# A change to a kernel

A Trainium2 kernel in raw Bass. Each change is traced through the code before it is run; then its result is given, and at the end why.

## The inputs

From the reference program:

~~~python
D_MODEL = 1024
BATCH = 1
SEQ = 1024
DEPTH = 1
CHUNK = 64
CONV_CH = D_MODEL // 2
CONV_WIDTH = 31
RET_HEADS = 8
RET_DV = (D_MODEL // 2) // RET_HEADS
RET_DK = RET_DV // 2
D_MIX = CONV_CH + RET_HEADS * RET_DV
N_MEM = 256
XATTN_HEADS = 4
XATTN_HEAD_DIM = D_MODEL // XATTN_HEADS
D_FF = 4 * D_MODEL
ROPE_BASE = 10000.0
EPS = 1e-6
IN_SPLITS = (CONV_CH, CONV_CH, RET_HEADS * RET_DK, RET_HEADS * RET_DK, RET_HEADS * RET_DV, RET_HEADS * RET_DV)
D_IN = sum(IN_SPLITS)
GRID_W = 64
CTX_LEN = 256
N_HEADS = 8
N_KV_HEADS = 2
HEAD_DIM = 64
GQA_GROUP = N_HEADS // N_KV_HEADS
ATT_WIDTH = N_HEADS * HEAD_DIM
KV_WIDTH = N_KV_HEADS * HEAD_DIM
CONV_WIDTH_2 = D_MODEL - ATT_WIDTH
CONV_GROUPS = 8
CONV_K = 3
WINDOW = 128
BLOCK = 128
ROPE_THETA = 10000.0
N_EXPERTS = 16
EC_CAPACITY_FACTOR = 2
D_EXPERT = 1024
IN_WIDTH = ATT_WIDTH + 2 * KV_WIDTH + 3 * CONV_WIDTH_2
_drawn_inputs = setup_inputs
def setup_inputs(seed=0):
    out = dict(first_inputs(seed))
    for name, value in second_inputs(seed + 1).items():
        if name != "x":
            out[name + "_2"] = value
    return out
def setup_inputs(seed=0):
    import zlib
    import numpy as np
    out = dict(_drawn_inputs(seed))
    spreads = {}
    factors = {'norm_mix_w': 2.868,
     'conv_b': 3.204,
     'conv_ln_w': 5.297,
     'conv_ln_b': 6.616,
     'ret_gn_w': 6.232,
     'norm_xattn_w': 8.0,
     'norm_mem_w': 8.0,
     'norm_mlp_w': 3.073,
     'ctx_2': 3.867,
     'b_ada_2': 4.615,
     'sink_2': 8.0,
     'g_ffn_2': 3.066}
    for name, (base, spread) in spreads.items():
        noise = np.random.default_rng([zlib.crc32(name.encode()), seed]).standard_normal(out[name].shape)
        drawn = base * np.exp(spread * noise) if base else spread * noise
        out[name] = __import__('jax').numpy.asarray(drawn.astype(out[name].dtype))
    for name, factor in factors.items():
        out[name] = (out[name] * factor).astype(out[name].dtype)
    return out
~~~

## The kernel

This version passes the check below. Parts that the changes do not touch are left out, as marked.

~~~python
from contextlib import ExitStack
import numpy as np
import concourse.bass as bass
from concourse import mybir
from concourse.alu_op_type import AluOpType as ALU
ACT = mybir.ActivationFunctionType
F32 = mybir.dt.float32
F32R = mybir.dt.float32r
BF16 = mybir.dt.bfloat16
I32 = mybir.dt.int32
U32 = mybir.dt.uint32
AX = mybir.AxisListType.X
P = 128
S = 1024
D = 1024
NT = S // P
KT = D // P
# ... lines 18 to 30 left out
NE, CAP = 16, 128
# ... lines 32 to 48 left out
def shape_constants():
# ... lines 50 to 56 left out
    tok = np.arange(S)
# ... lines 58 to 67 left out
    for h in range(HR):
        m = g[h] ** np.abs(i[:, None] - i[None, :]) * ((i[:, None] // 64) <= (i[None, :] // 64))
        r[:, RM + h * P:RM + (h + 1) * P] = m * scale
        rows = slice(32 * (h % 4), 32 * (h % 4) + 32)
# ... lines 72 to 77 left out
def build(nc, x, mem, positions, norm_mix_w, w_in, conv_w, conv_b, conv_ln_w, conv_ln_b, ret_gn_w, w_out,
# ... lines 79 to 81 left out
    mod_d = nc.dram_tensor("mod_rows", (2, 6 * D), F32, kind="Internal").ap()
    xsave_d = nc.dram_tensor("x_between_blocks", (S, D), F32, kind="Internal").ap()
    h2_d = nc.dram_tensor("expert_tokens", (S, D), F32, kind="Internal").ap()
    acc_d = nc.dram_tensor("expert_sums", (S, D), F32, kind="Internal").ap()
    BASE = 16512
    K = 1024
    O_RAW, O_WH, O_WL = BASE, BASE + 16 * K, BASE + 32 * K
    O_AH, O_AL = BASE + 48 * K, BASE + 80 * K
    O_R = BASE + 112 * K
    O_S = O_R + 80 * K + 512
    O_T = O_S + 7 * K + 256
    def at(name, shape, dt, off):
        return nc.alloc_sbuf_tensor_at(name, shape, dt, offset=off)
    raw = at("w_raw", [P, 2, 4, 512], F32, O_RAW)
    WH = at("w_hi", [P, 8, 512], F32R, O_WH)
    WL = at("w_lo", [P, 8, 512], F32R, O_WL)
    AH = at("act_hi", [P, 8, S], F32R, O_AH)
    AL = at("act_lo", [P, 8, S], F32R, O_AL)
    X = at("x_tokens", [P, NT, D], F32, O_R + 48 * K + 512)
    XN = at("x_normed", [P, 2, D], F32, O_R + 32 * K + 512)
    GAIN = at("gain_row", [P, D], F32, O_R + 40 * K + 512)
    SHIFT = at("shift_row", [P, D], F32, O_R + 44 * K + 512)
    o = O_S
    CST = at("consts_sb", [P, CPERS], F32, o); o += CPERS * 4
    SS = at("sum_squares", [P, 64], F32, o); o += 256
# ... lines 107 to 120 left out
    U = at("conv_in", [P, 4, S + PADT], F32, O_R)
    YC = at("conv_out", [P, 4, S], F32, O_R + 16 * K + 512)
# ... lines 123 to 160 left out
    MX = at("mem_rows", [P, 2, D], F32, O_T)
    CTH = at("ctx_hi", [P, 8, CTX], F32R, O_R)
    CTL = at("ctx_lo", [P, 8, CTX], F32R, O_R + 8 * K)
    CX = at("ctx_rows", [P, 2, D], F32, O_R + 16 * K + 512)
# ... lines 165 to 168 left out
    VX = at("x_v", [P, 2, D], F32, O_R + 40 * K + 512)
# ... lines 170 to 177 left out
    GF = at("gain_row_final", [P, D], F32, O_T + 4 * K)
    JUNK = at("squares_row", [P, D], F32, O_T)
    GC = at("ctx_gain_row", [P, D], F32, O_R + 24 * K + 512)
    SHC = at("ctx_shift_row", [P, D], F32, O_R + 28 * K + 512)
# ... lines 182 to 199 left out
    GT1 = at("gate_row1", [P, D], F32, O_R)
    SCT = at("scale_row", [P, D], F32, O_R + 4 * K)
    T1 = at("gated", [P, 2, 512], F32, O_T)
    HTR = at("router_in_T", [P, 2, 8, P], F32, O_R + 8 * K)
    WR = at("router_w", [P, 8, NE], F32, O_R + 16 * K + 512)
    o = O_R + 17 * K
    RST = at("router_stats", [P, 4, 8], F32, o); o += 128
    REX = at("router_exp", [P, 2, NE], F32, o); o += 128
    AFF = at("affinity", [P, 2, NE], F32, o); o += 128
    AFT = at("affinity_T", [NE, S], F32, o); o += 4096
    TV = at("top_values", [NE, CAP], F32, o); o += 512
    TI = at("top_index", [NE, CAP], U32, o); o += 512
    TIF = at("top_index_f32", [NE, CAP], F32, o); o += 512
    assert o <= O_R + 24 * K
    GV = at("gates", [P, NE], F32, O_R + 23 * K + 512)
    GI = at("token_of_slot", [P, NE], U32, O_R + 23 * K + 576)
    GVC = at("gate_now", [P, 1], F32, O_R + 23 * K + 640)
    EW = [at(f"expert_w{i}", [P, 4, D], F32, O_WH + 16 * K * i) for i in range(6)]
    XS = at("expert_rows", [P, D], F32, O_R + 24 * K)
    XTH = at("expert_rows_T_hi", [P, 8, P], F32R, O_R + 28 * K)
    XTL = at("expert_rows_T_lo", [P, 8, P], F32R, O_T)
    EWH = [at(f"expert_w_hi{i}", [P, 4, D], F32R, a) for i, a in enumerate((O_RAW, O_R + 32 * K + 512, O_R + 64 * K + 512, O_R + 4 * K))]
    EWL = [at(f"expert_w_lo{i}", [P, 4, D], F32R, O_WH + 16 * K * i) for i in range(4)]
    SG = at("expert_silu", [P, D], F32, O_R + 48 * K + 512)
    HE = at("expert_hidden", [P, D], F32, O_R + 52 * K + 512)
# ... lines 225 to 230 stand in the diff
        def sem(name):
            return stack.enter_context(nc.semaphore(name))
        w_raw = [sem("w_raw0"), sem("w_raw1")]
        w_hi, w_ready, w_used = sem("w_hi_made"), sem("w_ready"), sem("w_used")
        acc_ready, acc_act, acc_dve = sem("acc_ready"), sem("acc_free_act"), sem("acc_free_dve")
        nm_sd, nm_xn, nm_tp, nm_hi, nm_lo = (sem(s) for s in ("nm_sd", "nm_xn", "nm_tp", "nm_hi", "nm_lo"))
        nm_sq = sem("nm_sq")
        cst_in, x_in, vec_in, gain_in = sem("cst_in"), [sem(f"x_and_expert_w_in{t}") for t in range(NT)], sem("vec_in"), sem("gain_in")
        dve_link, act_link, pool_link = sem("dve_link"), sem("act_link"), sem("pool_link")
        links = {"dve": 0, "act": 0, "pool": 0}
        def dlink(ins):
            links["dve"] += 1
            ins.then_inc(dve_link, 1)
            nc.vector.wait_ge(dve_link, links["dve"])
# ... lines 245 to 284 left out
        def w_source(b, half):
            def cols(w, lo, n=512):
                return w[:, lo:lo + n].rearrange("(k p) n -> p k n", p=P)[:, 4 * half:4 * half + 4, :], n
            if b < 2:
                return [cols(w_in, CC * a + 256 * b, 256)[0] for a in range(2)], 512
            if b < B_WO:
                return cols(w_in, CC * b)
            if b < B_XQ:
                return cols(w_out, 512 * (b - B_WO))
            if b == B_XQ or b == B_XR:
                return cols(xq_w, 512 * (b == B_XR))
            if b < B_XR:
                return cols(xkv_w, 512 * (b - B_KV))
            if b < B_ML:
                return cols(xo_w, 512 * (b - B_XO))
            if b < B_W2:
                return cols(w_in_2[0], [0, 512, 1280, 1792, 768][b - B_I2], 256 if b == B_I2 + 1 else 512)
            return cols(w_out_2[0], 512 * (b - B_W2))
        def sp_load(b, half, src, width=512, when=None):
            if b >= 1:
                nc.sync.wait_ge(w_ready, 4 * (b - 1) + 2 * (half + 1) if when is None else when + 2 * (half + 1))
            if b < 2:
                for a in range(2):
                    nc.sync.dma_start(raw[:, half, :, 256 * a:256 * (a + 1)], src[a]).then_inc(w_raw[half], 16)
                return
            nc.sync.dma_start(raw[:, half, :, 0:width], src).then_inc(w_raw[half], 16)
# ... lines 311 to 333 left out
        def tok(t):
            return slice(t * P, (t + 1) * P)
# ... lines 336 to 355 left out
        def gemm_features(b, n0, before=None, after=None, off=0):
# ... lines 357 to 371 left out
        def norm_stats(i, src, junk=None):
            if i >= 2:
                nc.scalar.wait_ge(nm_tp, 2 * (i - 1))
            nc.scalar.activation(XN[:, i % 2, :] if junk is None else junk, src, ACT.Square,
                                 accum_out=SS[:, i:i + 1]).then_inc(nm_sq, 1)
            nc.scalar.wait_ge(nm_sq, i + 1)
            nc.scalar.activation(SD[:, i:i + 1], SS[:, i:i + 1], ACT.Sqrt, bias=EPSC[:, 0:1],
                                 scale=1.0 / D).then_inc(nm_sd, 1)
        def norm_rows(i, src, shift=None, gain=GAIN):
            nc.vector.wait_ge(nm_sd, i + 1)
            dlink(nc.vector.reciprocal(RS[:, i:i + 1], SD[:, i:i + 1]))
            r = nc.vector.scalar_tensor_tensor(out=XN[:, i % 2, :], in0=src, scalar=RS[:, i:i + 1], in1=gain[:, :],
                                               op0=ALU.mult, op1=ALU.mult)
            if shift is not None:
                dlink(r)
                r = nc.vector.tensor_tensor(XN[:, i % 2, :], XN[:, i % 2, :], shift[:, :], ALU.add)
# ... lines 388 to 403 left out
                                     ACT.Copy).then_inc(nm_hi, 1)
        def norm_lo(i, hi, dst):
            for hb in range(2):
                q = 2 * i + hb
                nc.vector.wait_ge(nm_hi, q + 1)
                nc.vector.tensor_tensor(dst[:, 4 * hb:4 * hb + 4, :],
                                        BK[4 + q % 4][:, :].rearrange("p (c n) -> p c n", c=4),
                                        hi[:, 4 * hb:4 * hb + 4, :], ALU.subtract).then_inc(nm_lo, 1)
        def a_hi(t):
# ... lines 413 to 422 stand in the diff
        def plain_rows(j, rows):
            nc.vector.wait_ge(pl_sd, j + 1)
            dlink(nc.vector.reciprocal(RS[:, 44 + j:45 + j], SD[:, 44 + j:45 + j]))
            nc.vector.scalar_tensor_tensor(out=rows, in0=rows, scalar=RS[:, 44 + j:45 + j], in1=GF[:, :],
                                           op0=ALU.mult, op1=ALU.mult).then_inc(pl_x, 1)
        def probs_copy(y, copy, eng, done):
            t, h, g = y // 8, y % 8, y // 4
            n = 5 if 0 < t < 7 else 4
            eng.wait_ge(at_t, y + 1)
            if g >= 2:
                eng.wait_ge(at_o, g - 1)
            copy(PT4[:, g % 2, 0:n, h % 4, :], PAIR[2][:, 0:n * P].rearrange("p (n q) -> p n q", n=n)).then_inc(done, 1)
        def residual_act(b, n0, ni, last=True):
            split_hi(b + 1)
            for t in range(NT):
# ... lines 438 to 442 left out
                norm_stats(ni + t, X[:, t, :])
            norm_hi(ni + 7, a_hi(7))
        def residual_dve(b, n0, ni, gain_count, loaded=None):
            for half in range(2):
                if half == 1:
                    nc.vector.wait_ge(gain_in, gain_count)
                for t in range(NT):
# ... lines 450 to 455 left out
                    xs = X[:, t, 512 * half:512 * (half + 1)]
                    nc.vector.tensor_tensor(xs, xs, acc(n), ALU.add).then_inc(acc_dve, 1)
                    if half == 1:
                        if t >= 1:
                            norm_lo(ni + t - 1, a_hi(t - 1), a_lo(t - 1))
                        norm_rows(ni + t, X[:, t, :])
# ... lines 462 to 467 left out
        ADA_COLS = 6 * D // 512
# ... lines 469 to 484 left out
        x2_in = [sem(f"x_again{t}") for t in range(NT)]
# ... lines 486 to 491 left out
        pl_sq, pl_sd, pl_x = sem("final_sum"), sem("final_rms"), sem("final_rows")
# ... lines 493 to 499 left out
        h2_out, x3_out = [sem("h2_out0"), sem("h2_out1")], sem("x3_out")
        x3_new, rt_r, rt_m, rt_e, rt_a, rt_at, rt_ac = (
            sem("router_" + s) for s in ("x", "sum", "max", "exp", "aff", "aff_T", "aff_copied"))
        tk, tk_tp, tk_out = sem("topk"), sem("topk_T"), sem("topk_out")
        ew_in, ew_half = x_in[:6], [sem(f"expert_w_half{i}") for i in range(3)]
        xs_in, y_out, y_free = sem("expert_rows_in"), sem("expert_out_stored"), sem("expert_out_free")
        ex_xl = sem("ex_rows_lo")
        W_SPLIT = 4 * (B_W2 + 2)
        ex_xt, ex_xc, ex_g, ex_sg, ex_u, ex_he, ex_ht, ex_hc, ex_d, ex_y, ex_gv = (
# ... lines 509 to 514 stand in the diff
            sp.dma_start(GAIN[:, :], norm_mix_w.partition_broadcast(P)).then_inc(cst_in, 16)
            for t in range(NT):
                sp.dma_start(X[:, t, :], x[0, tok(t), :]).then_inc(x_in[t], 16)
                if t == 0:
                    sp.dma_start(CST[:, :], consts).then_inc(cst_in, 16)
                if t == 3:
                    for half in range(2):
                        src, w = w_source(0, half)
                        sp_load(0, half, src, w)
            def load_blocks(first, last):
                for b in range(first, last):
                    for half in range(2):
                        src, w = w_source(b, half)
                        sp_load(b, half, src, w)
            load_blocks(1, B_WO)
            load_blocks(B_WO, B_ML)
            def up_piece(f, half):
                return mlp_up_w[:, bass.ds(f * FB, FB)].rearrange("(k p) n -> p k n", p=P)[:, 4 * half:4 * half + 4, :]
            def down_piece(f, half):
                return mlp_down_w[bass.ds(f * FB + 2 * P * half, 2 * P), :].rearrange("(k p) n -> p k n", p=P)
# ... lines 535 to 538 left out
            with sp.Fori(0, NFB - 1) as f:
                for half in range(2):
                    sp.wait_ge(w_ready, f * 8 + 4 * B_ML + 2 * (half + 1))
                    sp.dma_start(two_rows(half), down_piece(f, half)).then_inc(w_raw[half], 16)
                for half in range(2):
                    sp.wait_ge(w_ready, f * 8 + 4 * (B_ML + 1) + 2 * (half + 1))
                    sp.dma_start(raw[:, half, :, :], up_piece(f + 1, half)).then_inc(w_raw[half], 16)
            for half in range(2):
                sp.wait_ge(w_ready, 4 * (B_I2 - 2) + 2 * (half + 1))
                sp.dma_start(two_rows(half), mlp_down_w[(NFB - 1) * FB + 2 * P * half:(NFB - 1) * FB + 2 * P * (half + 1), :]
                             .rearrange("(k p) n -> p k n", p=P)).then_inc(w_raw[half], 16)
            for b in range(B_I2, B_W2 + 2):
                for half in range(2):
                    src, w = w_source(b, half)
                    sp_load(b, half, src, w)
            mats = (w_gate_2, w_up_2, w_down_2)
            frees = (ew_half[0], ex_g, ew_half[1], ex_u, ew_half[2], ex_d)
            def load_expert(e, m, half, when=None):
                slot = 2 * m + half
                if when is not None:
                    sp.wait_ge(frees[slot], when)
                w = mats[m]
                if isinstance(e, int):
                    src = w[0, e, 512 * half:512 * (half + 1), :]
                else:
                    src = w[0, bass.ds(e, 1), 512 * half:512 * (half + 1), :].rearrange("a k n -> (a k) n")
                sp.dma_start(EW[slot][:, :, :], src.rearrange("(k p) n -> p k n", p=P)).then_inc(ew_in[slot], 16)
            sp.wait_ge(acc_ready, T_W2 + 16)
            for m in range(3):
                for half in range(2):
                    load_expert(0, m, half)
            for m in range(2):
                for half in range(2):
                    load_expert(1, m, half, when=1)
            with sp.Fori(2, NE) as e:
                for m in range(2):
                    for half in range(2):
                        load_expert(e, m, half, when=e)
                for half in range(2):
# ... lines 578 to 583 stand in the diff
            def row(dst, src, s):
                nc.gpsimd.dma_start(dst, src.partition_broadcast(dst.shape[0])).then_inc(s, 16)
            pool.memset(EPSC[:, :], EPS).then_inc(pad_done, 1)
            pool.dma_start(C8[0:8, :], c_2[0].rearrange("(k p) -> k p", p=P)).then_inc(vec_in, 16)
            pool.dma_start(C8[8:16, :], c_ctx_2.rearrange("(k p) -> k p", p=P)).then_inc(vec_in, 16)
            pool.dma_start(VEC[0:TAPS, :], conv_w).then_inc(vec_in, 16)
            for n, v in enumerate((conv_b, conv_ln_w, conv_ln_b)):
                pool.dma_start(VEC[TAPS + n:TAPS + n + 1, :], v.rearrange("(a n) -> a n", a=1)).then_inc(vec_in, 16)
            pool.dma_start(VEC[34:37, :], conv_w_2[0]).then_inc(vec_in, 16)
# ... lines 593 to 632 left out
            for t in range(NT):
                pool.dma_start(X[:, t, :], x[0, tok(t), :]).then_inc(x2_in[t], 16)
# ... lines 635 to 646 left out
            def mod_store(f, i):
                pool.wait_ge(mod_made, 2 * (f - 1) + (i + 1))
                pool.sem_inc(pool_link, 1)
                pool.dma_start(mod_d[:, bass.ds(1024 * (f - 1) + 512 * i, 512)], MODB[:, i, :],
                               accum_op=ALU.add).then_inc(mod_out[i], 16)
            def ada_loads(f, first=False):
                for i in range(8):
# ... lines 654 to 658 left out
                    pool.dma_start(ADR[:, i % 2, :, :], w_ada_2[0, P * k:P * (k + 2), bass.ds(1024 * (f - 1) + 512 * (i // 4), 512)]
# ... lines 660 to 670 left out
            row(XN[:, 0, :], mod_d[0, D:2 * D], mod_in)
            row(SHIFT[:, :], mod_d[0, 0:D], mod_in)
# ... lines 673 to 677 left out
            row(SHC[:, :], mod_d[1, 0:D], rows_in)
            for t in range(NT):
                pool.wait_ge(pl_x, t + 1)
                pool.dma_start(xsave_d[tok(t), :], X[:, t, :]).then_inc(x_saved, 16)
            row(RT2[:, :, :].rearrange("p a n -> p (a n)"), mod_d[1, D:2 * D], rows_in)
# ... lines 683 to 689 left out
            row(GT1[:, :], mod_d[0, 2 * D:3 * D], mod_in)
            row(SCT[:, :], mod_d[0, 4 * D:5 * D], mod_in)
            pool.wait_ge(at_lo, 8)
            row(GAIN[:, :], g_ffn_2[0], mod_in)
            row(SHIFT[:, :], mod_d[0, 3 * D:4 * D], mod_in)
            for t in range(NT):
                pool.dma_start(X[:, t, :], xsave_d[tok(t), :]).then_inc(x2_in[t], 16)
            pool.dma_start(WR[:, :, :], w_router_2[0].rearrange("(k p) n -> p k n", p=P)).then_inc(wr_in, 16)
            for t in range(NT):
                pool.wait_ge(x3_new, t + 1)
                pool.dma_start(acc_d[tok(t), :], X[:, t, :]).then_inc(x3_out, 16)
                pool.wait_ge(nm_xn, N_EXP + t + 1)
                pool.dma_start(h2_d[tok(t), :], XN[:, t % 2, :]).then_inc(h2_out[t % 2], 16)
            row(GT2[:, :], mod_d[0, 5 * D:6 * D], gt2_in)
# ... lines 704 to 706 left out
            pool.wait_ge(tk_out, 1)
            row(GF[:, :], g_final_2, gain_in)
            pool.sem_inc(y_free, 1)
            def gather(e):
                pool.indirect_dma_start(XS[:, :], None, h2_d[:, :], bass.IndirectOffsetOnAxis(ap=GI[:, e:e + 1], axis=0)).then_inc(xs_in, 16)
            gather(0)
            for e in range(-2, NE):
                if e < NE - 3:
                    pool.wait_ge(ex_xt, e + 3)
# ... lines 716 to 732 stand in the diff
            act.activation(SD[:, 63:64], EPSC[:, 0:1], ACT.Sqrt)
            for t in range(NT):
                act.wait_ge(x_in[t], 16)
                norm_stats(N_MIX + t, X[:, t, :])
                if t >= 1:
                    norm_hi(N_MIX + t - 1, a_hi(t - 1))
                if t == 3:
                    split_hi(0)
            norm_hi(N_MIX + 7, a_hi(7))
# ... lines 742 to 759 left out
            for t in range(NT):
# ... lines 761 to 763 left out
                for h in range(HR):
                    c = slice(DV * h, DV * (h + 1))
                    i_ = act.activation(V[:, t, c], acc(T_V + t)[:, c], ACT.Copy, accum_out=VS[:, 0, h:h + 1])
                alink(i_)
                alink(act.activation(VS[:, 1, :], VS[:, 0, :], ACT.Copy, scale=-1.0 / DV))
                for h in range(HR):
                    c = slice(DV * h, DV * (h + 1))
# ... lines 771 to 791 left out
            def ln_square(h):
                act.wait_ge(ln_d, h + 1)
                act.activation(half(SQ, h), half(YC, h), ACT.Square).then_inc(ln_sq, 1)
# ... lines 795 to 807 left out
            for t in range(NT):
# ... lines 809 to 815 left out
                act.activation(YSQ[:, :], BK[7][:, :], ACT.Square).then_inc(ret_sq, 1)
# ... lines 817 to 858 left out
            for u in range(16 + 2):
                if u < 16:
# ... lines 861 to 863 left out
                    for h in range(2):
                        i_ = act.activation(PX[:, u % 2, 256 * h:256 * (h + 1)], BK[4 + u % 2][:, 256 * h:256 * (h + 1)], ACT.Exp,
                                            bias=XM[:, u, h:h + 1], scale=XD ** -0.5, accum_out=XL[:, u, h:h + 1])
# ... lines 867 to 911 left out
            for t in range(NT + 2):
                if t < NT:
# ... lines 914 to 916 left out
                    plain_stats(t, X[:, t, :])
                if 1 <= t <= NT:
                    act.wait_ge(pl_x, t)
                    norm_stats(N_B2 + t - 1, X[:, t - 1, :])
# ... lines 921 to 961 left out
            for v in range(64 + 14):
                if 2 <= v <= 65 and v % 2 == 0:
                    probs_copy(v - 2, lambda dst, src: act.activation(dst, src, ACT.Copy), act, at_ca)
                if 1 <= v <= 64:
# ... lines 966 to 971 left out
                    act.activation(P2[:, x % 2, 0:w], PAIR[x % 2][:, 0:w], ACT.Exp, bias=NM2[:, x:x + 1], scale=AD ** -0.5,
                                   accum_out=L2[:, x:x + 1]).then_inc(at_e, 1)
# ... lines 974 to 987 left out
            def router_exp(t):
                act.wait_ge(rt_m, t + 1)
                act.activation(REX[:, t % 2, :], BK[6 + t % 2][:, 0:NE], ACT.Exp, bias=RST[:, 0, t:t + 1],
                               accum_out=RST[:, 1, t:t + 1]).then_inc(rt_e, 1)
            def router_copy(t):
                act.wait_ge(rt_at, t + 1)
                act.activation(AFT[:, tok(t)], BK[6 + t % 2][0:NE, P:2 * P], ACT.Copy).then_inc(rt_ac, 1)
# ... lines 995 to 1002 left out
            for t in range(NT + 4):
                if 1 <= t <= NT:
                    h2_copy(t - 1)
                if t < NT:
# ... lines 1007 to 1011 left out
                    norm_stats(N_EXP + t, X[:, t, :])
# ... lines 1013 to 1016 left out
            def expert_w_hi(slot, e):
                act.wait_ge(ew_in[slot], 16 * e + 32)
                for j in range(2):
                    act.activation(EWH[slot][:, 2 * j:2 * j + 2, :], EW[slot][:, 2 * j:2 * j + 2, :], ACT.Copy).then_inc(w_hi, 1)
            def expert_rows_hi(e):
                act.wait_ge(ex_xt, e + 1)
                act.activation(XTH[:, :, :], PAIR[3][:, :].rearrange("p (c n) -> p c n", c=8), ACT.Copy).then_inc(ex_xc, 1)
# ... lines 1024 to 1032 left out
            def expert_act(e, more=True, first=False):
                act.wait_ge(ex_g, e + 1)
                if not first:
                    act.wait_ge(ex_he, e)
                act.activation(SG[:, :], PAIR[0][:, :], ACT.Silu).then_inc(ex_sg, 1)
                if more:
                    expert_w_hi(0, e + 1)
                    expert_w_hi(1, e + 1)
                    expert_rows_hi(e + 1)
                    expert_w_hi(2, e + 1)
                    expert_w_hi(3, e + 1)
                act.wait_ge(ex_ht, e + 1)
                act.activation(HTE[:, :, :], PAIR[3][:, :].rearrange("p (c n) -> p c n", c=8), ACT.Copy).then_inc(ex_hc, 1)
            expert_act(0, first=True)
            with act.Fori(1, NE - 1) as e:
# ... lines 1048 to 1055 stand in the diff
            for t in range(NT):
                norm_rows(N_MIX + t, X[:, t, :])
                if t >= 1:
                    norm_lo(N_MIX + t - 1, a_hi(t - 1), a_lo(t - 1))
                if t == 3:
                    split_lo(0)
                if t == 5:
                    dve.wait_ge(vec_in, 16 * 9)
                    dve.wait_ge(c_tp, 2)
                    dve.tensor_copy(VT[:, :, :], BK[3][:, 64:212].rearrange("p (c r) -> p c r", c=4)).then_inc(vt_sb, 1)
# ... lines 1066 to 1069 left out
            def angles():
                dlink(dve.tensor_copy(POSF[:, :], POS[:, :]))
                dlink(dve.tensor_tensor(ANG[:, :, :], POSF[:, :].unsqueeze(2).to_broadcast([P, NT, 16]),
# ... lines 1073 to 1077 left out
                for n, (turn, back) in enumerate(((0.25, np.pi / 2), (0.0, 0.0))):
                    a = ANK[:, n, :, :]
                    kk = RT[:, n, 0:128].rearrange("p (t f) -> p t f", t=NT)
                    dlink(dve.tensor_scalar(kk, ANG[:, :, :], float(1 / TWO_PI), float(turn), ALU.mult, ALU.add))
                    dlink(dve.tensor_scalar(kk, kk, MAGIC, None, ALU.add))
                    dlink(dve.tensor_scalar(kk, kk, MAGIC, None, ALU.subtract))
                    dlink(dve.scalar_tensor_tensor(out=a, in0=kk, scalar=-c1, in1=ANG[:, :, :], op0=ALU.mult, op1=ALU.add))
                    dlink(dve.scalar_tensor_tensor(out=a, in0=kk, scalar=-c2, in1=a, op0=ALU.mult, op1=ALU.add))
                    dlink(dve.scalar_tensor_tensor(out=a, in0=kk, scalar=-c3, in1=a, op0=ALU.mult, op1=ALU.add))
                    dlink(dve.tensor_scalar(a, a, float(back), None, ALU.add))
                    dlink(dve.tensor_scalar(kk, a, float(1 / TWO_PI), MAGIC, ALU.mult, ALU.add))
                    dlink(dve.tensor_scalar(kk, kk, MAGIC, None, ALU.subtract))
                    dlink(dve.scalar_tensor_tensor(out=a, in0=kk, scalar=-TWO_PI, in1=a, op0=ALU.mult, op1=ALU.add))
                    dlink(dve.tensor_scalar(a, a, 3.1415925, None, ALU.min))
                    dlink(dve.tensor_scalar(a, a, -3.1415925, None, ALU.max))
# ... lines 1093 to 1104 left out
            def conv_tap(c, halves):
                j = taps_done[c][halves[0]]
                lo, n = 512 * halves[0], 512 * len(halves)
                src, dst = U[:, c, j + lo:j + lo + n], YC[:, c, lo:lo + n]
                w = VT[:, c, j:j + 1]
                if j == 0:
                    i1 = max(i for i, (cc, part, h) in enumerate(CONV_ORDER) if cc == c and part == "a" and h in halves)
                    dve.wait_ge(acc_dve, freed(T_C + i1)[1])
                    i_ = dve.tensor_scalar(dst, src, w, VT[:, c, 31:32], ALU.mult, ALU.add)
                else:
                    dve.wait_ge(conv_n, max(last_tap[c][h] for h in halves))
                    i_ = dve.scalar_tensor_tensor(out=dst, in0=src, scalar=w, in1=dst, op0=ALU.mult, op1=ALU.add)
# ... lines 1117 to 1130 left out
            def rope(t):
# ... lines 1132 to 1141 left out
                dlink(dve.tensor_tensor(tmp[3], ps[:, :, 1, :], co, ALU.mult))
                q = QK[:, t, :].rearrange("p (h a f) -> p h a f", a=2, f=16)
                dve.tensor_tensor(q[:, :, 0, :], tmp[0], tmp[1], ALU.subtract)
                dve.tensor_tensor(q[:, :, 1, :], tmp[2], tmp[3], ALU.add).then_inc(acc_dve, 1)
# ... lines 1146 to 1187 left out
            def ret_state_new(t):
                dve.wait_ge(ret_kv, t + 1)
                dlink(dve.tensor_tensor(TKV[:, :, :], BK[0][:, :].rearrange("p (g n) -> p g n", g=2),
# ... lines 1191 to 1193 left out
                for g in range(2):
                    i_ = dve.scalar_tensor_tensor(out=STATE[:, g, :], in0=STATE[:, g, :], scalar=RGQ[:, g:g + 1],
                                                  in1=TKV[:, g, :], op0=ALU.mult, op1=ALU.add)
                i_.then_inc(ret_state, 1)
            def ret_var_sum(t):
                dve.wait_ge(ret_sq, t + 1)
                dve.tensor_reduce(YST[:, 1, :], YSQ[:, :].rearrange("p (h f) -> p h f", f=DV), AX, ALU.add).then_inc(ret_var, 1)
            def ret_scale(t):
                dve.wait_ge(ret_sd, t + 1)
                dlink(dve.reciprocal(YST[:, 3, :], YST[:, 2, :]))
# ... lines 1204 to 1245 left out
            residual_dve(B_WO, T_WO, N_XAT, 16, x2_in)
# ... lines 1247 to 1253 left out
            for u in range(16 + 3):
                if u < 16:
                    dve.wait_ge(xa_s, u + 1)
                    ps = BK[4 + u % 2].rearrange("p (h n) -> p h n", h=2)
                    dlink(dve.tensor_reduce(XM[:, u, :], ps, AX, ALU.max))
# ... lines 1259 to 1265 left out
                if u < 16:
                    dve.wait_ge(xa_e, u + 1)
                    dlink(dve.reciprocal(XL[:, u, :], XL[:, u, :]))
# ... lines 1269 to 1279 left out
            def ada_piece(f, i, both, first=False):
# ... lines 1281 to 1286 left out
                for k in (kk, kk + 1):
                    for v in vs:
# ... lines 1289 to 1291 left out
                        else:
                            dve.wait_ge(ada_n, done + (len(vs) * (k - 1) + v + 1))
                            ins = dve.scalar_tensor_tensor(out=sums, in0=w, scalar=CS[:, v, k:k + 1], in1=sums,
                                                           op0=ALU.mult, op1=ALU.add)
# ... lines 1296 to 1298 left out
            def mlp_block(f, after=None, both=None, first=False):
# ... lines 1300 to 1309 left out
                for q in range(16):
# ... lines 1311 to 1314 left out
                    xs = X[:, q // 2, 512 * (q % 2):512 * (q % 2 + 1)]
                    dve.tensor_tensor(xs, xs, acc(n), ALU.add).then_inc(acc_dve, 1)
# ... lines 1317 to 1320 left out
            def two_norms(t):
                if t == 0:
                    dve.wait_ge(mod_in, 64)
                    dve.scalar_tensor_tensor(out=GAIN[:, :], in0=XN[:, 0, :], scalar=1.0, in1=GAIN[:, :], op0=ALU.add,
                                             op1=ALU.mult).then_inc(gain_made, 1)
                    dve.wait_ge(gain_made, 1)
                if 1 <= t <= NT:
                    plain_rows(t - 1, X[:, t - 1, :])
                if 2 <= t <= NT + 1:
                    norm_rows(N_B2 + t - 2, X[:, t - 2, :], shift=SHIFT)
# ... lines 1331 to 1343 left out
            dve.scalar_tensor_tensor(out=GC[:, :], in0=RT2[:, :, :].rearrange("p a n -> p (a n)"), scalar=1.0, in1=GC[:, :],
                                     op0=ALU.add, op1=ALU.mult).then_inc(gain_made, 1)
# ... lines 1346 to 1350 left out
            def rotate(src, dst, heads, t):
# ... lines 1352 to 1354 left out
                dve.tensor_tensor(tmp[0], src[:, :, 0, :], co, ALU.mult)
                dve.tensor_tensor(tmp[1], src[:, :, 1, :], si, ALU.mult)
                dve.tensor_tensor(tmp[2], src[:, :, 0, :], si, ALU.mult)
                dlink(dve.tensor_tensor(tmp[3], src[:, :, 1, :], co, ALU.mult))
                dve.tensor_tensor(dst[:, :, 0, :], tmp[0], tmp[1], ALU.subtract)
                return dve.tensor_tensor(dst[:, :, 1, :], tmp[2], tmp[3], ALU.add)
            for r in range(18):
# ... lines 1362 to 1372 left out
                if r < 8:
                    rotate(acc(n).rearrange("p (h a f) -> p h a f", a=2, f=32), q.rearrange("p (h a f) -> p h a f", a=2, f=32),
                           8, r).then_inc(acc_dve, 1)
                    continue
# ... lines 1377 to 1379 left out
                if r < 10:
                    dlink(dve.tensor_copy(q[:, 0:P], acc(n)[:, 0:P]))
                else:
                    dlink(rotate(acc(n)[:, 0:P].rearrange("p (h a f) -> p h a f", a=2, f=32),
# ... lines 1384 to 1397 left out
            for j in range(3):
                for c in range(4):
                    if j == 0:
                        i_ = dve.tensor_scalar(C2[:, c, :], U2[:, c, 0:S], VT[:, c, 34:35], None, ALU.mult)
                    else:
                        dve.wait_ge(c2_n, 4 * (j - 1) + c + 1)
                        i_ = dve.scalar_tensor_tensor(out=C2[:, c, :], in0=U2[:, c, j:j + S], scalar=VT[:, c, 34 + j:35 + j],
                                                      in1=C2[:, c, :], op0=ALU.mult, op1=ALU.add)
# ... lines 1406 to 1417 left out
            for v in range(64 + 15):
                if 2 <= v <= 65 and v % 2 == 1:
                    probs_copy(v - 2, dve.tensor_copy, dve, at_c)
                if v < 64:
# ... lines 1422 to 1424 left out
                    dlink(dve.tensor_reduce(M2[:, v:v + 1], PAIR[v % 2][:, 0:w], AX, ALU.max))
                    dve.tensor_scalar(NM2[:, v:v + 1], M2[:, v:v + 1], -AD ** -0.5, NSINK[:, h:h + 1], ALU.mult,
                                      ALU.min).then_inc(at_m, 1)
                    if h == 7:
                        dve.wait_ge(at_m, v + 1)
                        dve.tensor_tensor(ES2[:, 8 * t:8 * t + 8], NM2[:, 8 * t:8 * t + 8], SINK[:, :], ALU.add).then_inc(at_sx, 1)
                if v >= 9 and (v - 9) % 8 == 0 and v < 64 + 9:
# ... lines 1432 to 1434 left out
                    dlink(dve.tensor_tensor(ls, ls, ES2[:, 8 * t:8 * t + 8], ALU.add))
                    dlink(dve.reciprocal(ls, ls))
# ... lines 1437 to 1451 left out
            dve.scalar_tensor_tensor(out=GAIN[:, :], in0=SCT[:, :], scalar=1.0, in1=GAIN[:, :], op0=ALU.add,
                                     op1=ALU.mult).then_inc(gain_made, 1)
            dve.wait_ge(gain_made, 3)
            def router_max(t):
                dve.wait_ge(rt_r, t + 1)
                dlink(dve.tensor_reduce(RST[:, 2, t:t + 1], BK[6 + t % 2][:, 0:NE], AX, ALU.max))
                dve.tensor_scalar(RST[:, 0, t:t + 1], RST[:, 2, t:t + 1], -1.0, None, ALU.mult).then_inc(rt_m, 1)
            def router_norm(t):
                dve.wait_ge(rt_e, t + 1)
                dlink(dve.reciprocal(RST[:, 3, t:t + 1], RST[:, 1, t:t + 1]))
# ... lines 1462 to 1464 left out
            for half in range(2):
                for t in range(NT + (4 if half else 0)):
                    if t < NT:
# ... lines 1468 to 1470 left out
                        dve.wait_ge(x2_in[t], 32)
                        dve.wait_ge(acc_ready, n + 1)
                        xs = X[:, t, 512 * half:512 * (half + 1)]
# ... lines 1474 to 1476 left out
                        i_ = dve.tensor_tensor(xs, xs, tmp, ALU.add)
                        if half == 1:
                            i_.then_inc(x3_new, 1)
                        else:
                            dlink(i_)
                    if half == 1:
                        if t < NT:
                            norm_rows(N_EXP + t, X[:, t, :], shift=SHIFT)
# ... lines 1485 to 1488 left out
            for r in range(CAP // 8):
                v8 = TV[:, 8 * r:8 * r + 8]
                dlink(dve.max(out=v8, in_=AFT[:, :]))
                indexed = dve.max_index(out=TI[:, 8 * r:8 * r + 8], in_max=v8, in_values=AFT[:, :])
                if r < CAP // 8 - 1:
                    dlink(dve.match_replace(out=AFT[:, :], in_to_replace=v8, in_values=AFT[:, :], imm_value=-1.0))
            dlink(indexed)
            dve.tensor_copy(TIF[:, :], TI[:, :]).then_inc(tk, 1)
            dve.wait_ge(tk_tp, 1)
            dve.tensor_copy(GV[:, :], BK[6][:, 0:NE])
            dve.tensor_copy(GI[:, :], BK[6][:, 64:64 + NE]).then_inc(tk_out, 1)
            dve.wait_ge(tk_out, 1)
            dve.sem_inc(ex_y, 1)
            dve.wait_ge(gt2_in, 16)
            def expert_hidden(e, first=False):
                dve.wait_ge(ex_sg, e + 1)
                dve.wait_ge(ex_u, e + 1)
                if not first:
                    dve.wait_ge(ex_ht, e)
                dve.tensor_tensor(HE[:, :], SG[:, :], PAIR[1][:, :], ALU.mult).then_inc(ex_he, 1)
            def expert_y(e1):
                dve.wait_ge(ex_y, e1)
                dve.tensor_copy(GVC[:, :], GV[:, bass.ds(e1 - 1, 1)] if not isinstance(e1, int) else GV[:, e1 - 1:e1]).then_inc(ex_gv, 1)
                dve.wait_ge(ex_gv, e1)
                dve.wait_ge(ex_d, e1)
                dve.wait_ge(y_free, e1)
                dve.scalar_tensor_tensor(out=YE[:, :], in0=PAIR[2][:, :], scalar=GVC[:, 0:1], in1=GT2[:, :], op0=ALU.mult,
                                         op1=ALU.mult).then_inc(ex_y, 1)
            def expert_w_lo(slot, e):
                for j in range(2):
                    c = slice(2 * j, 2 * j + 2)
                    dve.wait_ge(w_hi, 8 * e + (W_SPLIT + 2 * slot + j + 1))
                    dve.tensor_tensor(EWL[slot][:, c, :], EW[slot][:, c, :], EWH[slot][:, c, :], ALU.subtract).then_inc(w_ready, 1)
            def expert_rows_lo(e):
                dve.wait_ge(ex_xc, e + 1)
                dve.tensor_tensor(XTL[:, :, :], PAIR[3][:, :].rearrange("p (c n) -> p c n", c=8), XTH[:, :, :],
                                  ALU.subtract).then_inc(ex_xl, 1)
            def expert_dve(e, first=False, more=True):
                if more:
                    expert_w_lo(0, e + 1)
                expert_hidden(e, first)
                if more:
                    expert_w_lo(1, e + 1)
                    expert_rows_lo(e + 1)
                    expert_w_lo(2, e + 1)
                    expert_w_lo(3, e + 1)
                if not first:
                    expert_y(e)
            expert_w_lo(0, 0)
            expert_rows_lo(0)
            for slot in range(1, 4):
                expert_w_lo(slot, 0)
# ... lines 1541 to 1551 stand in the diff
            for t in range(4):
                norm_transpose(N_MIX + t)
            pe.wait_ge(vec_in, 16 * 9)
            pe.transpose(BK[2][:, 0:16], C8[:, :], CST[0:16, CI:CI + 16]).then_inc(c_tp, 1)
            for c in range(4):
                m = pe.transpose(BK[3][:, 64 + 37 * c:64 + 37 * (c + 1)], VEC[:, c * P:(c + 1) * P], CST[0:37, CI:CI + 37])
            m.then_inc(c_tp, 1)
            for i, (c, part, h) in enumerate(CONV_ORDER):
                b, n = c // 2, T_C + i
                if i == 0:
# ... lines 1562 to 1816 left out
            for v in range(64 + 11):
                if 2 <= v <= 65:
# ... lines 1819 to 1824 left out
                    for n in range(5 if 0 < y // 8 < 7 else 4):
                        m = pe.transpose(PAIR[2][:, n * P:(n + 1) * P], P2[:, y % 2, n * P:(n + 1) * P], IDN)
                    m.then_inc(at_t, 1)
                if v < 64:
# ... lines 1829 to 1831 left out
                    ps = PAIR[v % 2]
# ... lines 1833 to 1867 left out
            def router(t):
# ... lines 1869 to 1873 left out
                for k in range(8):
                    m = pe.matmul(BK[6 + t % 2][:, 0:NE], HTR[:, t % 2, k, :], WR[:, k, :], start=(k == 0), stop=(k == 7))
                m.then_inc(rt_r, 1)
            def aff_transpose(t):
                pe.wait_ge(rt_a, t + 1)
                pe.transpose(BK[6 + t % 2][0:NE, P:2 * P], AFF[:, t % 2, :], IDN).then_inc(rt_at, 1)
# ... lines 1880 to 1890 left out
            pe.transpose(BK[6][:, 0:NE], TV[:, :], CST[0:NE, CI:CI + NE])
            pe.transpose(BK[6][:, 64:64 + NE], TIF[:, :], CST[0:NE, CI:CI + NE]).then_inc(tk_tp, 1)
            def rows_T(e):
                pe.wait_ge(xs_in, 16 * e + 16)
                for k in range(8):
                    m = pe.transpose(PAIR[3][:, k * P:(k + 1) * P], XS[:, k * P:(k + 1) * P], IDN)
                m.then_inc(ex_xt, 1)
            def product(pair, lhs, slot, e, full, half_done):
                for k in range(8):
                    if k % 4 == 0:
                        pe.wait_ge(ew_in[slot + k // 4], 16 * e + 32)
                    for half in range(2):
                        m = pe.matmul(PAIR[pair][:, 512 * half:512 * (half + 1)], lhs[:, k, :],
                                      EW[slot + k // 4][:, k % 4, 512 * half:512 * (half + 1)], start=(k == 0), stop=(k == 7))
# ... lines 1905 to 1907 left out
            def split_product(pair, slot, e, full, half_done):
                for k in range(8):
                    w = slot + k // 4
                    if k % 2 == 0:
                        pe.wait_ge(w_ready, 8 * e + (W_SPLIT + 2 * slot + k // 2 + 1))
                    for half in range(2):
                        c = slice(512 * half, 512 * (half + 1))
                        m = mm3(PAIR[pair][:, c], XTH[:, k, :], XTL[:, k, :], EWH[w][:, k % 4, c], EWL[w][:, k % 4, c], k == 0, k == 7)
                    if k == 3:
                        m.then_inc(half_done, 1)
                m.then_inc(full, 1)
            def gate_up(e, first=False):
                pe.wait_ge(ex_xl, e + 1)
                if not first:
                    pe.wait_ge(ex_sg, e)
                split_product(0, 0, e, ex_g, ew_half[0])
                if not first:
                    pe.wait_ge(ex_he, e)
                split_product(1, 2, e, ex_u, ew_half[1])
            def down(e1):
                pe.wait_ge(ex_hc, e1)
                pe.wait_ge(ex_y, e1)
                product(2, HTE, 4, e1 - 1, ex_d, ew_half[2])
            def hidden_T(e, copies):
                pe.wait_ge(ex_he, e + 1)
                pe.wait_ge(ex_xl, copies)
                for k in range(8):
                    m = pe.transpose(PAIR[3][:, k * P:(k + 1) * P], HE[:, k * P:(k + 1) * P], IDN)
                m.then_inc(ex_ht, 1)
            pe.wait_ge(tk_out, 1)
            rows_T(0)
            gate_up(0, first=True)
            pe.wait_ge(ex_xl, 1)
            rows_T(1)
            hidden_T(0, 2)
            with pe.Fori(1, NE - 1) as e:
                gate_up(e)
                pe.wait_ge(ex_hc, e)
# ... lines 1946 to 1955 stand in the diff
         "w_router_2", "w_gate_2", "w_up_2", "w_down_2", "g_final_2"]
def kernel(**inputs):
    import concourse.bacc as bacc
    from concourse.bass_utils import run_bass_kernel_spmd
    nc = bacc.Bacc("TRN2", target_bir_lowering=False, num_devices=1)
    arrays, args = {}, {}
    c, r = shape_constants()
    for name, a in [(n, np.ascontiguousarray(inputs[n])) for n in NAMES] + [("consts", c), ("rconsts", r)]:
        arrays["in_" + name] = a
        args[name] = nc.dram_tensor("in_" + name, a.shape, mybir.dt.from_np(a.dtype), kind="ExternalInput").ap()
    out = nc.dram_tensor("out_0", (1, S, D), F32, kind="ExternalOutput").ap()
    build(nc, **args, out=out)
    return run_bass_kernel_spmd(nc, [arrays], core_ids=[0]).results[0]["out_0"]
~~~

## The check

Each version is built for the chip and then run in the instruction-level simulator with its race detector on. The run must end, and the outputs must be finite and agree with the reference within bounds. A version can fail by a data race, a semaphore race, a deadlock, NaN or inf, wrong values, a read of memory that it has not written, or a refusal by the build. The simulator fills memory that was never written with NaN and refuses most reads of bytes that still belong to an earlier tile.

## Change 1, to the kernel above

~~~diff
--- before.py
+++ after.py
@@ -225,6 +225,9 @@
     HTE = at("expert_hidden_T", [P, 8, P], F32, O_R + 56 * K + 512)
     YE = at("expert_out", [P, D], F32, O_R + 60 * K + 512)
     GT2 = at("gate_row2", [P, D], F32, O_R)
+    XB = at("final_rows", [P, NT, D], F32, O_RAW)
+    JB = at("final_squares", [P, D], F32, O_WL)
+    XZ = at("last_rows", [P, D], F32, O_WL + 4 * K)
     PAIR = [nc.alloc_psum_tensor(f"banks{2 * i}{2 * i + 1}", [P, 1024], F32) for i in range(4)]
     BK = [PAIR[i // 2][:, 512 * (i % 2):512 * (i % 2 + 1)] for i in range(8)]
     with ExitStack() as stack:
@@ -413,10 +416,10 @@
             return AH[:, :, tok(t)]
         def a_lo(t):
             return AL[:, :, tok(t)]
-        def plain_stats(j, src):
+        def plain_stats(j, src, junk=JUNK):
             if j >= 1:
                 nc.scalar.wait_ge(pl_sd, j)
-            nc.scalar.activation(JUNK[:, :], src, ACT.Square, accum_out=SS[:, 44 + j:45 + j]).then_inc(pl_sq, 1)
+            nc.scalar.activation(junk[:, :], src, ACT.Square, accum_out=SS[:, 44 + j:45 + j]).then_inc(pl_sq, 1)
             nc.scalar.wait_ge(pl_sq, j + 1)
             nc.scalar.activation(SD[:, 44 + j:45 + j], SS[:, 44 + j:45 + j], ACT.Sqrt, bias=EPSC[:, 0:1],
                                  scale=1.0 / D).then_inc(pl_sd, 1)
@@ -509,6 +512,8 @@
             sem("ex_" + s) for s in ("rows_T", "rows_copied", "gate", "silu", "up", "hidden", "hidden_T", "hidden_copied",
                                      "down", "out", "gate_col"))
         fin_out = sem("final_out")
+        BULK = [x_in[6], x_in[7], x_in[0], x_in[1], x_in[2], x_in[2], x_in[3], x_in[3]]
+        BULK_COUNT = [32, 32, 288, 288, 304, 304, 304, 304]
         block = stack.enter_context(nc.Block())
         @block.sync
         def _(sp):
@@ -578,6 +583,12 @@
                     load_expert(e - 1, 2, half, when=e - 1)
             for half in range(2):
                 load_expert(NE - 1, 2, half, when=NE - 1)
+            sp.wait_ge(y_out, 16 * (NE - 1))
+            for t in range(NT):
+                sp.dma_start(XB[:, t, :], acc_d[tok(t), :]).then_inc(BULK[t], 16)
+            for t in range(NT):
+                sp.wait_ge(pl_x, 8 + t + 1)
+                sp.dma_start(out[0, tok(t), :], XB[:, t, :]).then_inc(fin_out, 16)
             sp.wait_ge(fin_out, 16 * NT)
         @block.gpsimd
         def _(pool):
@@ -716,17 +727,18 @@
                     gather(e + 3)
                 if e < 0:
                     continue
+                if e == NE - 1:
+                    pool.indirect_dma_start(XZ[:, :], None, acc_d[:, :], bass.IndirectOffsetOnAxis(ap=GI[:, e:e + 1], axis=0)).then_inc(xs_in, 16)
+                    continue
                 pool.wait_ge(ex_y, e + 2)
                 pool.indirect_dma_start(acc_d[:, :], bass.IndirectOffsetOnAxis(ap=GI[:, e:e + 1], axis=0), YE[:, :], None,
                                         compute_op=ALU.add).then_inc(y_out, 16)
                 pool.wait_ge(y_out, 16 * e + 16)
                 pool.sem_inc(y_free, 1)
-            for t in range(NT):
-                pool.dma_start(X[:, t, :], acc_d[tok(t), :]).then_inc(x2_in[t], 16)
-            for t in range(NT):
-                pool.wait_ge(pl_x, 8 + t + 1)
-                pool.dma_start(out[0, tok(t), :], X[:, t, :]).then_inc(fin_out, 16)
             pool.wait_ge(fin_out, 16 * NT)
+            pool.wait_ge(pl_x, 8 + NT + 1)
+            pool.indirect_dma_start(out[0], bass.IndirectOffsetOnAxis(ap=GI[:, NE - 1:NE], axis=0), XZ[:, :], None).then_inc(y_out, 16)
+            pool.wait_ge(y_out, 16 * NE)
         @block.scalar
         def _(act):
             act.wait_ge(pad_done, 1)
@@ -1048,8 +1060,10 @@
                 expert_act(e)
             expert_act(NE - 1, more=False)
             for t in range(NT):
-                act.wait_ge(x2_in[t], 48)
-                plain_stats(8 + t, X[:, t, :])
+                act.wait_ge(BULK[t], BULK_COUNT[t])
+                plain_stats(8 + t, XB[:, t, :], JB)
+            act.wait_ge(ex_y, NE + 3)
+            plain_stats(8 + NT, XZ[:, :], JB)
         @block.vector
         def _(dve):
             dve.wait_ge(cst_in, 32)
@@ -1541,11 +1555,22 @@
             expert_dve(0, first=True)
             with dve.Fori(1, NE - 1) as e:
                 expert_dve(e)
-            expert_dve(NE - 1, more=False)
-            expert_y(NE)
+            expert_y(NE - 1)
+            expert_hidden(NE - 1)
+            dve.wait_ge(ex_y, NE)
+            dve.tensor_copy(GVC[:, :], GV[:, NE - 1:NE]).then_inc(ex_gv, 1)
+            dve.wait_ge(ex_gv, NE)
             dve.wait_ge(gain_in, 64)
             for t in range(NT):
-                plain_rows(8 + t, X[:, t, :])
+                plain_rows(8 + t, XB[:, t, :])
+            dve.wait_ge(xs_in, 16 * NE + 16)
+            for half in range(2):
+                cols = slice(512 * half, 512 * (half + 1))
+                dve.wait_ge(ex_d, NE + half)
+                dlink(dve.scalar_tensor_tensor(out=YE[:, cols], in0=PAIR[2][:, cols], scalar=GVC[:, 0:1], in1=GT2[:, cols],
+                                               op0=ALU.mult, op1=ALU.mult))
+                dve.tensor_tensor(XZ[:, cols], XZ[:, cols], YE[:, cols], ALU.add).then_inc(ex_y, 1)
+            plain_rows(8 + NT, XZ[:, :])
         @block.tensor
         def _(pe):
             pe.wait_ge(cst_in, 32)
@@ -1946,10 +1971,22 @@
                 rows_T(e + 1)
                 down(e)
                 hidden_T(e, e + 2)
-            gate_up(NE - 1)
+            pe.wait_ge(ex_xl, NE)
+            pe.wait_ge(ex_sg, NE - 1)
+            split_product(0, 0, NE - 1, ex_g, ew_half[0])
             down(NE - 1)
+            pe.wait_ge(ex_he, NE - 1)
+            split_product(1, 2, NE - 1, ex_u, ew_half[1])
             hidden_T(NE - 1, NE)
-            down(NE)
+            pe.wait_ge(ex_hc, NE)
+            pe.wait_ge(ex_y, NE)
+            for half in range(2):
+                for k in range(8):
+                    if half == 0 and k % 4 == 0:
+                        pe.wait_ge(ew_in[4 + k // 4], 16 * (NE - 1) + 32)
+                    m = pe.matmul(BK[4 + half][:, :], HTE[:, k, :], EW[4 + k // 4][:, k % 4, 512 * half:512 * (half + 1)],
+                                  start=(k == 0), stop=(k == 7))
+                m.then_inc(ex_d, 1)
 NAMES = ["x", "mem", "positions", "norm_mix_w", "w_in", "conv_w", "conv_b", "conv_ln_w", "conv_ln_b", "ret_gn_w", "w_out",
          "norm_xattn_w", "norm_mem_w", "xq_w", "xkv_w", "xo_w", "norm_mlp_w", "mlp_up_w", "mlp_down_w", "norm_f_w",
          "c_2", "ctx_2", "c_ctx_2", "w_ada_2", "b_ada_2", "g_mix_2", "w_in_2", "conv_w_2", "sink_2", "w_out_2", "g_ffn_2",
~~~

### Trace

1. The hunks, in order.
 - New names: XB (32 KiB at O_RAW), JB (4 KiB at O_WL), XZ (4 KiB at O_WL + 4K).
 - `plain_stats` takes a junk buffer.
 - BULK and BULK_COUNT reuse `x_in[6], x_in[7], x_in[0..3]`.
 - SP waits y_out 240, loads acc_d into XB, and stores XB to out on pl_x.
 - Pool turns trip e = 15 into a gather of acc_d rows into XZ, drops the X reload and stores, and ends with a scatter of XZ into out.
 - ACT runs the stats on XB, then waits `ex_y, NE + 3` and does XZ.
 - DVE does expert_y(15), expert_hidden(15), a GVC copy, the XB rows, two half-row adds on ex_y, then the XZ rows.
 - PE runs gate(15), down(15), up(15), hidden_T(15), then the last down by halves into BK[4] and BK[5].

2. Do XB, JB and XZ cover bytes still in use? Relative to BASE, XB is 0 to 32K, which is EWH[0] plus EW[0]/EWL[0]. JB is 32K to 36K and XZ is 36K to 40K, both in EW[1]/EWL[1]. The last reader is the gate product of expert 15, `split_product(0, 0, NE - 1, ex_g, ew_half[0])`. SP starts after y_out 240, the scatter of expert 14, which Pool issued after `ex_y` 16. That increment follows expert_y(15), which waits ex_d 15, incremented by `down(NE - 1)` behind the gate on PE. The Trainium skill (TensorE: Matmul & The Clock Gate) says matmuls start and end in program order, so ex_d 15 implies the gate is finished. The XZ gather comes after `pool.wait_ge(y_out, 16 * e + 16)` with e = 14, the same 240. JB is written by ACT after a BULK wait. All three are ordered.

3. Are the BULK counts exact? `x_in[6]` and `x_in[7]` hold 16 from the first load, so one more DMA makes 32. `x_in[0]` holds 16 + 16·16 = 272 after expert 15, so 288; `x_in[1]` likewise. `x_in[2]` and `x_in[3]` each take two DMAs, 272 + 32 = 304, and both tiles wait for the full 304. The Trainium skill (DMA: Bandwidth & Descriptors) warns that a partial count from two DMAs on one semaphore proves nothing; here only the total is awaited. Slots 4 and 5, where PE waits `16 * (NE - 1) + 32` = 272, are not reused. The counts agree.

4. Can the reordered PE and DVE streams block each other? PE down(15) needs ex_hc 15 from expert_act(14) and ex_y 15 from expert_y(14), both in the loops. Up(15) needs ex_he 15, from expert_hidden(14). DVE expert_y(15) needs ex_d 15 and y_free 15; y_free is 1 plus one per scatter, so scatter 13 suffices. expert_hidden(15) needs ex_sg 16, ex_u 16 and ex_ht 15. ACT copies HTE after ex_ht 16, which PE gives behind down(15), so HTE is no longer read. No cycle here.

5. Does the last down overwrite PAIR[2] early? PE waits `ex_y, NE` = 16, the increment of expert_y(15) that read PAIR[2]. ex_d becomes 16 after half 0 and 17 after half 1, and DVE waits `NE + half`, 16 then 17. While DVE reads BK[4], PE may write BK[5], another bank. No collision.

6. The GVC copy follows `dve.wait_ge(ex_y, NE)`, so its last reader is done; ex_gv becomes 16, as awaited. YE is rewritten after `xs_in` 272: sixteen gathers give 256 and the XZ gather makes 272. Pool issued that gather after scatter 14 completed, so YE is no longer being read. XZ is filled before its add. Closed.

7. Stats columns for the seventeenth call: 44 + 16 = 60, within SS's 64; RS's width is on left-out lines. pl_sq, pl_sd and pl_x count to 17.

8. Is `act.wait_ge(ex_y, NE + 3)`, that is 19, ever met? The increments of ex_y in the printed code, by hand:
 - `dve.sem_inc(ex_y, 1)`: 1.
 - `expert_dve(0, first=True)`: no expert_y, still 1.
 - The loop e = 1 to 14: expert_y(1) makes 2, expert_y(7) makes 8, expert_y(14) makes 15.
 - `expert_y(NE - 1)`: 16.
 - The final half loop: `.then_inc(ex_y, 1)` on the XZ add, 17 then 18.

 The inner `dlink(...)` increments dve_link only, and the GVC copies increment ex_gv. The total is 18.

9. Could a left-out line add one more? The counts say not: Pool's `pool.wait_ge(ex_y, e + 2)` takes 2 for e = 0 as the sign that expert_y(1) wrote YE. A hidden early increment would let that scatter read YE before it is written, so the passing version fixes the count at 1 plus the calls. In the earlier version expert_y(16) also ran and reached 17; the change replaced that one increment by two, which gives 18, one short of 19.

10. Following the wait: ACT stops at 19 and never runs `plain_stats(8 + NT, XZ[:, :], JB)`, so pl_sd stays at 16. DVE, in `plain_rows(8 + NT, ...)`, waits pl_sd 17 and makes no pl_x 17. Pool, past fin_out 128, waits `pl_x, 8 + NT + 1` = 17 for ever. SP ends normally, since the eight bulk stores need only pl_x up to 16. Three engines hang.

11. Weighing: buffer reuse, shared DMA semaphores, PSUM halves and the reordered products are all closed by named waits. The missing nineteenth ex_y increment is independent of schedule and met on every run, with no earlier fault found ahead of it. The forecast is a run that does not end, ACT held at ex_y 18 of 19.

Verdict before the run: it deadlocks (chance of passing: 3 in 100).

### Result

The version deadlocked.

~~~text
DeadlockException: Deadlock detected!
simulate(): machine quiescent with 7 timeline(s) still parked — deadlock:
  The program has branches, so an instruction said to be still to come may never run.
  Core 0: ACT is stuck at I-3015 (EventSemaphore, just before kernel.py:422): ex_out (Sem252) is 18 and must be >= 19. Everything found on this core that adds to it has run; DVE I-6404 (TensorTensor, kernel.py:1572) is the last in program order.
  Core 0: PL is stuck at I-876 (RegisterMove, just before kernel.py:740): final_rows (Sem199) is 16 and must be >= 17. DVE I-6408 (TensorScalarPtr, kernel.py:429) would add 1, but comes 1 instruction after I-6406, where DVE is stuck.
  Core 0: PE is stuck at I-15549 (EventSemaphore, just after kernel.py:1987): barrier_Pool_Activation_PE_DVE_SP_release (Sem97) is 0 and must be >= 1. PL I-15556 (EventSemaphore) would add 4, but comes 5 instructions after I-876, where PL is stuck.
  Core 0: DVE is stuck at I-6406 (Reciprocal, kernel.py:428): final_rms (Sem198) is 16 and must be >= 17. ACT I-3018 (Activation, kernel.py:424) would add 1, but comes 2 instructions after I-3015, where ACT is stuck.
  Core 0: SP is stuck at I-15553 (EventSemaphore, just after kernel.py:591): barrier_Pool_Activation_PE_DVE_SP_release (Sem97) is 0 and must be >= 1. PL I-15556 (EventSemaphore) would add 4, but comes 5 instructions after I-876, where PL is stuck.
~~~

## Trying a fix

Step 8 found this fault: ACT stands at `act.wait_ge(ex_y, NE + 3)`, and the message gives ex_out 18 against 19. The final_rms and final_rows waits at 16 of 17 follow from it. The repair must await the two half adds, 18, which is `NE + 2`.

~~~diff
--- before.py
+++ after.py
@@ -1063,5 +1063,5 @@
                 act.wait_ge(BULK[t], BULK_COUNT[t])
                 plain_stats(8 + t, XB[:, t, :], JB)
-            act.wait_ge(ex_y, NE + 3)
+            act.wait_ge(ex_y, NE + 2)
             plain_stats(8 + NT, XZ[:, :], JB)
         @block.vector
~~~

The count 18 arrives only with the second half's XZ add, and the first half's add precedes it on DVE, so ACT reads a finished XZ. Then pl_sd and pl_x reach 17 and Pool scatters after fin_out 128. The new risk is the tail that has not yet run: statistics column 60, whose RS width is left out, and the row scatter into `out[0]`. Both look sound, so a pass is expected. Chance of passing: 93 in 100.

The patched version passed the check.

The pass confirms that 18 is reachable and that the tail behind it, statistics column 60 and the scatter into `out[0]` included, ends with right values in the simulator; the patched version was not run on a chip. The patch cures the fault and gives up nothing of the change: the wait still covers both half adds. The forecast left the width of RS open, since it stands on left-out lines.

## Why change 1 failed

The rule is arithmetic from the code: a wait must not exceed the total of all increments that can reach its semaphore. Before the change, the highest printed wait on `ex_y` was Pool's `pool.wait_ge(ex_y, e + 2)` at e = 15, exactly the total that `expert_y(NE)` produced, and ACT's tail waited on `x2_in` instead.

A chip would stall in the same way (not run): the Trainium skill (Debugging Trainium Hangs) lists unsatisfiable semaphore waits among the causes of hangs.

The trace in hindsight. The forecast was right, and by the real cause: steps 8 and 10 decided it.

Step 10 is false in "SP ends normally" and "Three engines hang": the message lists five stuck engines, with SP and PE parked at the closing barrier for Pool's release.

Step 7 left the width of RS to unprinted lines, and step 9 inferred that no hidden increment exists. The message settles step 9. The patched version's pass shows, for the simulator only, that the shared counts 32, 288 and 304 of step 3 are reached.

To carry over. When a change touches the increments of a semaphore or a wait on it, total every increment that can reach it, from its first increment through the loops and the tail, and check that no wait's constant exceeds that total.
